# A change to a kernel

A Trainium2 kernel in Tile. Each change is traced through the code before it is run; then its result is given, and at the end why.

## The inputs

From the reference program:

~~~python
D_MODEL = 1024
BATCH = 1
SEQ = 512
DEPTH = 1
MEM_LEN = 256
EPS = 1e-6
SSD_HEADS = 16
SSD_HEAD_DIM = 64
SSD_WIDTH = SSD_HEADS * SSD_HEAD_DIM
SSD_GROUPS = 4
SSD_STATE = 128
CONV_WIDTH = 4
SSD_CHUNK = 128
CONV_CH = SSD_WIDTH + 2 * SSD_GROUPS * SSD_STATE
DA_HEADS = 8
DA_HEAD_DIM = 64
DA_V_DIM = 2 * DA_HEAD_DIM
DA_WIDTH = DA_HEADS * DA_V_DIM
Q_BLOCK = 128
NUM_BUCKETS = 32
MAX_DISTANCE = 128
IN_SIZES = (SSD_WIDTH, CONV_CH, SSD_HEADS, DA_WIDTH, DA_WIDTH, DA_WIDTH)
IN_WIDTH = SSD_WIDTH + CONV_CH + SSD_HEADS + 3 * DA_WIDTH
MIX_WIDTH = SSD_WIDTH + DA_WIDTH
CROSS_HEADS = 4
CROSS_HEAD_DIM = D_MODEL // CROSS_HEADS
D_FF = 2816
kernel_name = 'hymba_ssd_diffattn_macaron_layer'
~~~

The reference program's inputs, by name, type and shape:

~~~text
x: float32 [1, 512, 1024]
mem: float32 [1, 256, 1024]
norm_ffn1_w: float32 [1, 1024]
ffn1_w_in: float32 [1, 1024, 5632]
ffn1_w_out: float32 [1, 2816, 1024]
norm_mix_w: float32 [1, 1024]
w_in_mix: float32 [1, 1024, 6160]
conv_w: float32 [1, 4, 2048]
conv_b: float32 [1, 2048]
dt_bias: float32 [1, 16]
a_log: float32 [1, 16]
d_skip: float32 [1, 16]
ssd_norm_w: float32 [1, 1024]
lambda_q1: float32 [1, 64]
lambda_k1: float32 [1, 64]
lambda_q2: float32 [1, 64]
lambda_k2: float32 [1, 64]
subln_w: float32 [1, 128]
rel_bias: float32 [32, 8]
w_out_mix: float32 [1, 2048, 1024]
norm_cross_w: float32 [1, 1024]
norm_mem_w: float32 [1, 1024]
w_cq: float32 [1, 1024, 1024]
w_ck: float32 [1, 1024, 1024]
w_cv: float32 [1, 1024, 1024]
w_co: float32 [1, 1024, 1024]
norm_ffn2_w: float32 [1, 1024]
ffn2_w_in: float32 [1, 1024, 5632]
ffn2_w_out: float32 [1, 2816, 1024]
norm_final_w: float32 [1024]
~~~

## The kernel

This version passes the check below. Parts that the changes do not touch are left out, as marked.

~~~python
from contextlib import ExitStack, contextmanager
from itertools import chain, islice
import math
import numpy as np
import concourse.bass as bass
import concourse.tile as tile
from concourse import mybir
from concourse.masks import make_identity, make_upper_triangular
F32 = mybir.dt.float32
R32 = mybir.dt.float32r
AF = mybir.ActivationFunctionType
ALU = mybir.AluOpType
AX = mybir.AxisListType
P = 128
T = 512
D = 1024
KT = D // P
NF = 22
MEM = 256
EPS = 1e-6
NPLAIN = 6
THIRDS = ((0, 8), (8, 8), (16, 6))
THIRDS2 = ((0, 6), (6, 8), (14, 8))
NUM_BUCKETS = 32
MAX_DISTANCE = 128
RW = 640
NSLOT = 55
NHALF = 16
LEAD = 4
W = {"h0": 3.4, "hs": 3.3, "hv": 3.0, "hp": 6.75}
W |= {"g0": 8.28, "gc": 0.75, "gx": 0.92, "gb": 2.59, "gs": 0.51, "ga": 4.0, "gd": 6.9, "gy": 0.38, "gq": 11.02, "gn": 6.52}
W |= {"v": 21.8, "c0": 4.97, "cs": 3.0, "ct": 4.82}
SPLIT, AHEAD = 5, 2
MASKED = 8e30
B11, B12, B21, B22 = range(4)
LAMBDA_INIT = 0.8 - 0.6 * math.exp(-0.3 * 0)
C_FFN1, C_MIX, C_CROSS, C_MEM, C_FFN2, C_SSD = (8 * i for i in range(6))
C_CONVB = 48
C_CONVW = 64
C_SUBLN = 128
C_DSKIP = 129
NPAR = 137
class Order:
    def __init__(self):
        self.t = 0.0
        self.dense = []
        self.chains = []
    def add(self, gen):
        self.dense.append(gen)
    def spawn(self, gen, after=0.0):
        self.chains.append([self.t + after, gen])
    def step(self, c):
        try:
            c[0] = self.t + next(c[1])
        except StopIteration:
            self.chains.remove(c)
    def run(self):
        blocked = None
        while self.dense or self.chains:
            ready = [c for c in self.chains if c[0] <= self.t]
            if ready:
                self.step(ready[0])
# ... lines 63 to 74 left out
def body(tc, a, dbg=None):
# ... lines 76 to 78 left out
    cp = ctx.enter_context(tc.tile_pool(name="cp", bufs=1))
    wp = ctx.enter_context(tc.tile_pool(name="wp", bufs=3))
    sp = ctx.enter_context(tc.tile_pool(name="sp", bufs=NSLOT))
    tiny = ctx.enter_context(tc.tile_pool(name="tiny", bufs=6))
    acc_p = ctx.enter_context(tc.tile_pool(name="accp", bufs=4, space=bass.MemoryType.PSUM))
    aux_p = ctx.enter_context(tc.tile_pool(name="auxp", bufs=4, space=bass.MemoryType.PSUM))
    dram = ctx.enter_context(tc.tile_pool(name="dram", bufs=1, space=bass.MemoryType.DRAM))
    uid = [0]
    def nm(s):
        uid[0] += 1
        return f"{s}_{uid[0]}"
    def s2(s, dt=F32, shape=(P, T)):
        if math.prod(shape[1:]) <= T // 2:
            return sp.tile(list(shape), dt, tag="s1", name=nm(s), bufs=NHALF)
        return sp.tile(list(shape), dt, tag="s2", name=nm(s))
    def s4(s):
        return sp.tile([P, 4, T // 2], F32, tag=s, name=nm(s), bufs=1)
    def small(s, n, bufs=None):
        return tiny.tile([P, n], F32, tag=s, name=nm(s), bufs=bufs)
    def acc(s, shape=(P, T)):
        return acc_p.tile(list(shape), F32, tag="acc", name=nm(s))
    def aux(s, shape=(P, T)):
        return aux_p.tile(list(shape), F32, tag="aux", name=nm(s))
    def dump(name, t):
        if dbg and name in dbg:
            nc.sync.dma_start(dbg[name], t.bitcast(F32) if t.dtype == R32 else t)
    last, start, last_sum, recent, newest, newest_mm = [], [], [], [], [], []
    V, S, G = nc.vector, nc.scalar, nc.gpsimd
    od = Order()
    def mm(out, w, x, start, stop):
        od.t += (1 if w.dtype == R32 else 4) * (x.free_size() + 8) / 2400
        newest_mm[:] = [nc.tensor.matmul(out, w, x, start=start, stop=stop).ins]
    def transpose(out, x):
        od.t += 2 * (P + 8) / 2400
        nc.tensor.transpose(out, x, ident)
    def split_into(hi, lo, src, scale=None):
        if scale is None:
            return (
                S.activation(hi, src, AF.Copy),
                V.tensor_tensor(lo, src, hi.bitcast(F32), ALU.subtract),
            )
        return (
            S.activation(hi, src, AF.Copy, scale=scale),
            V.scalar_tensor_tensor(lo, src, scale, hi.bitcast(F32), ALU.mult, ALU.subtract),
        )
    def split(s, src, scale=None, half=False, n=T):
        if half:
            both = s2(s, R32, (P, 2, T // 2))
            hi, lo = both[:, 0], both[:, 1]
        else:
            hi, lo = s2(s + "h", R32, (P, n)), s2(s + "l", R32, (P, n))
        last[:] = [i.ins for i in split_into(hi, lo, src, scale)]
        return hi, lo
    def load_w(src, n=D):
        raw = wp.tile([P, n], F32, tag="wr", name=nm("wr"), bufs=6)
        nc.sync.dma_start(raw, src)
        hi = wp.tile([P, n], R32, tag="wh", name=nm("wh"))
        lo = wp.tile([P, n], R32, tag="wl", name=nm("wl"))
        with ExitStack() as after:
            for i in start:
                after.enter_context(tc.issue_after(i))
            recent[:] = [i.ins for i in split_into(hi, lo, raw)]
        return hi, lo
    @contextmanager
    def behind(ins):
        with ExitStack() as after:
            for i in ins:
                after.enter_context(tc.issue_after(i))
            yield
    H = T // 2
    S1, S2, S3, S4 = "S1", "S2", "S3", "S4"
    def halves(t):
        return t.rearrange("p (f t) -> p f t", f=2)
    def hl(pair, sl):
        return pair[0][:, sl], pair[1][:, sl]
    def sums_of(b11, b21, b22, b12, pair=None):
        return next(r for r in sums_in_steps(b11, b21, b22, b12, pair) if r)
    def sums_in_steps(b11, b21, b22, b12, pair=None):
        s31, s24 = s2("s31"), s2("s24")
        if pair is None:
            V.tensor_tensor(s31[:, :H], b11, b21, ALU.subtract)
            V.tensor_tensor(s31[:, H:], b21, b22, ALU.subtract)
        else:
            V.tensor_tensor(halves(s31), *pair, ALU.subtract)
        V.tensor_tensor(s24[:, :H], s31[:, H:], b11, ALU.subtract)
        V.tensor_tensor(s24[:, H:], s24[:, :H], b12, ALU.add)
        s31 = split("s31", s31)
        yield
        s24 = split("s24", s24)
        lo, hi = slice(0, H), slice(H, T)
        yield {S3: hl(s31, lo), S1: hl(s31, hi), S2: hl(s24, lo), S4: hl(s24, hi)}
    def block_sums(k0, gain, blocks):
        fe, fo = s2("fe"), s2("fo")
        V.tensor_scalar(fe, x[k0], par[:, gain + k0 : gain + k0 + 1], None, ALU.mult)
        V.tensor_scalar(fo, x[k0 + 1], par[:, gain + k0 + 1 : gain + k0 + 2], None, ALU.mult)
        return blocks | sums_of(fe[:, :H], fe[:, H:], fo[:, H:], fo[:, :H])
    def of_halves(even, odd):
        lo, hi = slice(0, H), slice(H, T)
        return {"11": hl(even, lo), "12": hl(odd, lo), "22": hl(odd, hi)}
    def add_product(ps, w, xs, which, first, ks=None):
        wh, wl = w
        n = len(xs)
        for f in range(2):
            out = ps[:, f * H : (f + 1) * H]
            for kp in ks or range(n):
                wc = slice((f * n + kp) * P, (f * n + kp + 1) * P)
                xh, xl = xs[kp][which]
                for j, (a_, b_) in enumerate(((wh, xh), (wh, xl), (wl, xh))):
                    od.t += (H + 32) / 2400
                    newest_mm[:] = [nc.tensor.matmul(out, a_[:, wc], b_, start=first and f == 0 and kp == 0 and j == 0, stop=kp == n - 1 and j == 2, skip_group_check=True).ins]
                yield
    def raw_w(src, *more, n=D):
        raw = wp.tile([P, n], F32, tag="wr", name=nm("wr"), bufs=6)
        nc.sync.dma_start(raw, src)
        for m in more:
            last_sum[:] = [G.dma_start(raw, m, accum_op=ALU.add).ins]
        return raw
    def split_w(raw):
        hi = wp.tile([P, raw.shape[1]], R32, tag="wh", name=nm("wh"))
        lo = wp.tile([P, raw.shape[1]], R32, tag="wl", name=nm("wl"))
        newest[:] = [split_into(hi, lo, raw)[0].ins]
        return hi, lo
    def quad(xs, src, ready, fresh=False):
        b12, b11, b22, b21 = src[0], src[1], src[2], src[3]
        m1 = raw_w(b11)
        if ready:
            t, t2, m2, m7, m3 = raw_w(ready[0]), raw_w(ready[1]), raw_w(b21), raw_w(b12, b22), raw_w(b22)
            t4 = m2
        else:
            t, m3, m2, m7 = raw_w(b12, b11), raw_w(b22), raw_w(b21), raw_w(b12, b22)
            t2 = t4 = t
        a_ps = acc("qa")
        e_ps = acc("qe")
        b_ps = acc("qb")
        w1, w5 = split_w(m1), split_w(t)
        second = list(newest)
        if fresh:
            n = len(xs)
            yield from add_product(a_ps, w1, xs, "11", True, range(n - 1))
            yield from add_product(e_ps, w5, xs, S1, True, range(n - 1))
            yield from add_product(a_ps, w1, xs, "11", False, range(n - 1, n))
            with behind(second):
                S.activation(b_ps, a_ps, AF.Copy)
            yield from add_product(e_ps, w5, xs, S1, False, range(n - 1, n))
        else:
            yield from add_product(a_ps, w1, xs, "11", True)
            with behind(second):
                S.activation(b_ps, a_ps, AF.Copy)
            yield from add_product(e_ps, w5, xs, S1, True)
        p5 = s2("p5")
        S.activation(p5, e_ps, AF.Copy)
        if not ready:
            V.tensor_tensor(t2, t, m3, ALU.add)
        yield from add_product(b_ps, split_w(t2), xs, S2, False)
        if not ready:
            V.tensor_tensor(t4, t2, m2, ALU.add)
        u2 = s2("u2")
        S.activation(u2, b_ps, AF.Copy)
        V.tensor_tensor(e_ps, e_ps, u2, ALU.subtract)
        yield from add_product(a_ps, split_w(m2), xs, "12", False)
        w7 = split_w(m7)
        if ready:
            V.tensor_tensor(t4, t2, m2, ALU.add)
        yield from add_product(b_ps, w7, xs, S3, False)
        c22 = s2("c22")
        V.tensor_tensor(c22, p5, b_ps, ALU.subtract)
        yield from add_product(e_ps, split_w(m3), xs, S4, False)
        yield from add_product(b_ps, split_w(t4), xs, "22", False)
        yield (a_ps, b_ps), (e_ps, c22)
    def mm3(ps, w, x, first, last, wc=slice(None), xc=slice(None)):
        (wh, wl), (xh, xl) = w, x
        mm(ps, wh[:, wc], xh[:, xc], first, False)
        mm(ps, wh[:, wc], xl[:, xc], False, False)
        mm(ps, wl[:, wc], xh[:, xc], False, last)
    def proj(ps, w, xs, ks=None):
        n = len(xs)
        for k in ks or range(n):
            mm3(ps, w, xs[k], k == 0, k == n - 1, wc=slice(k * P, (k + 1) * P))
            yield
    par = cp.tile([P, NPAR], F32, name="par")
    nc.sync.dma_start(par, a["par"])
    x, wa = [], []
    for k in range(KT):
        xk = cp.tile([P, T], F32, name=f"x{k}")
        nc.sync.dma_start(xk, a["xT"][k])
        x.append(xk)
        w = s2("wa")
        nc.sync.dma_start(w, a["f1a"][k])
        wa.append(w)
    ident = cp.tile([P, P], F32, name="ident")
    make_identity(nc, ident)
    ones = cp.tile([P, P], F32, name="ones")
    V.memset(ones, 1.0)
    ones_r = cp.tile([P, P], R32, name="ones_r")
    S.activation(ones_r, ones, AF.Copy)
    for _ in range(7):
        nc.tensor.matmul(acc("init"), ones_r, ones_r[:, None, :].to_broadcast([P, 4, P]), start=True, stop=True)
    mhalf = cp.tile([P, 4], F32, name="mhalf")
    V.memset(mhalf, -0.5)
    euler = cp.tile([P, 1], F32, name="euler")
    V.memset(euler, math.e)
    tri = cp.tile([P, P], F32, name="tri")
    make_upper_triangular(nc, tri, val=1.0)
    triq = cp.tile([P, P], F32, name="triq")
    make_upper_triangular(nc, triq, val=0.25)
    def inv_rms_cols(ps, nb, scale, eps):
        v = small("nv", nb)
        V.tensor_scalar(v, ps, scale, eps, ALU.mult, ALU.add)
        col = small("ncol", nb, bufs=6)
        G.tensor_tensor(col, v, mhalf[:, :nb], ALU.pow)
        return col
    def row_of(col, nb):
        pr = aux("nrow", (P, nb * P))
        with behind(list(newest_mm)):
            for b in range(nb):
                mm(pr[:, b * P : (b + 1) * P], col[:, b : b + 1].to_broadcast([P, P]), ident, True, True)
        return pr
    class Stat:
        def __init__(self, n_tok=T):
            self.n = n_tok
            self.acc = None
            self.row = None
        def add(self, xk):
            if self.acc is None:
                self.acc = s2("nacc", shape=(P, self.n))
                S.activation(self.acc, xk, AF.Square)
            else:
                sq = s2("nsq", shape=(P, self.n))
                S.activation(sq, xk, AF.Square)
                V.tensor_tensor(self.acc, self.acc, sq, ALU.add)
        def finish(self, apart=2.5):
            nb = self.n // P
            ps = aux("nps", (P, nb))
            for b in range(nb):
                mm(ps[:, b : b + 1], self.acc[:, b * P : (b + 1) * P], ones[:, 0:1], True, True)
            self.col = inv_rms_cols(ps, nb, 1.0 / D, EPS)
            yield apart
            pr = row_of(self.col, nb)
            self.row = s2("row", shape=(P, nb * P))
            S.activation(self.row, pr, AF.Copy)
    def make_h(k, c):
        return split("hm", x[k], par[:, c + k : c + k + 1])
    def normed(st, c, dst):
        yield from st.finish()
        hf = {}
        for k in range(KT + 1):
            if k < KT:
                hf[k] = s2("hf")
                V.scalar_tensor_tensor(hf[k], x[k], par[:, c + k : c + k + 1], st.row, ALU.mult, ALU.mult)
            if k > 0:
                dst.append(split("hn", hf.pop(k - 1)))
                yield 1.6
    def gated(pg, pu, row):
        gate = s2("gate")
        V.tensor_tensor(gate, pg, row, ALU.mult)
        S.activation(gate, gate, AF.Silu)
        if pu is not None:
            V.tensor_tensor(gate, pu, gate, ALU.mult)
        return gate
    def ffn_quads(xs, wq, st, nq, made, places, sums=None, fresh=False):
        for q in range(nq):
            for out in quad(xs, next(wq), next(sums) if sums else None, fresh and q == 0):
                if out is None:
                    yield
            gs, us = out
            gate, th = s4("gate"), s4("th")
            for i in range(2):
                row = st.row[:, None, i * H : (i + 1) * H].to_broadcast([P, 2, H])
                V.tensor_tensor(gate[:, 2 * i : 2 * i + 2], halves(gs[i]), row, ALU.mult)
            S.activation(gate, gate, AF.Silu)
            for i in range(2):
                V.tensor_tensor(th[:, places[i]], halves(us[i]), gate[:, 2 * i : 2 * i + 2], ALU.mult)
            made(th)
            yield
    def whole_tiles(g):
        def made(th):
            for f in range(2):
                g.append(split("g", th[:, 2 * f : 2 * f + 2].rearrange("p a b -> p (a b)")))
        return made
    BY_TILE = slice(0, None, 2), slice(1, None, 2)
    BY_BLOCK = slice(0, None, 3), slice(1, 3)
    def block_tiles(g, n):
        def steps(th, blocks, apart):
            b11 = [s2("g11" + p_, R32, (P, H)) for p_ in "hl"]
            split_into(*b11, th[:, 0])
            blocks["11"] = tuple(b11)
            yield apart
            for sums in sums_in_steps(*(th[:, i] for i in range(4)), pair=(th[:, 0:2], th[:, 1:3])):
                blocks |= sums or {}
                yield apart
            raw = split("g", th[:, 2:4].rearrange("p a b -> p (a b)"))
            lo, hi = slice(0, H), slice(H, T)
            blocks |= {"22": hl(raw, lo), "12": hl(raw, hi)}
        def made(th):
            g.append({})
            if len(g) < n:
                od.spawn(steps(th, g[-1], 2.9), 2.9)
            else:
                for _ in steps(th, g[-1], 0.0):
                    pass
        return made
    def ffn_first(h, wa):
        ps = [acc("pa"), aux("pa"), acc("pa"), aux("pa")]
        for k in range(KT):
            for n in range(4):
                mm3(ps[n], wa[k], h[k], k == 0, k == KT - 1, wc=slice(n * P, (n + 1) * P))
            yield
        yield ps[0], ps[2]
        yield ps[1], ps[3]
    def ffn1(h, wa, on_final, at_out):
        row4, xs = None, []
        wq, plain = iter(a["f1q"]), a["f1i"]
        for ti, (_, nf) in enumerate(THIRDS):
            g = []
            nq = nf // 2
            if ti == 0:
                for made in ffn_first(h, wa):
                    if made is None:
                        yield
                    else:
                        g.append(split("g", gated(*made, st1.row)))
                row4 = s2("row4")
                V.tensor_scalar(row4, st1.row, 0.5, None, ALU.mult)
                for n in range(NPLAIN - 2):
                    xs.append(block_sums(2 * n, C_FFN1, of_halves(h[2 * n], h[2 * n + 1])))
                    pg, pu = acc("pg"), acc("pu")
                    yield from proj(pg, load_w(plain[n][0]), h)
                    yield from proj(pu, load_w(plain[n][1]), h)
                    g.append(split("g", gated(pg, pu, st1.row)))
                nq -= NPLAIN // 2
            yield from ffn_quads(xs, wq, st1, nq, whole_tiles(g), BY_TILE)
            at_out(ti)
            for o in range(KT):
                po = acc("po")
                yield from proj(po, load_w(a[f"f1o{ti}"][o], nf * P), g)
                upd = s2("upd")
                V.tensor_tensor(upd, po, row4, ALU.mult)
                V.tensor_tensor(x[o], x[o], upd, ALU.add)
                if ti == len(THIRDS) - 1:
                    on_final(o)
    st1 = Stat()
    h1, wa_s = [], []
    for k in range(KT):
        h1.append(make_h(k, C_FFN1))
        wa_s.append(split("wa", wa[k]))
    start.extend(last)
    with tc.issue_after(start[0]):
        for k in range(KT):
            st1.add(x[k])
    st_mix, h = Stat(), []
    def beside(ti):
        if ti == 1:
            od.spawn(prepare())
            od.spawn(memory_norm())
        elif ti == 2:
            od.spawn(memory_prep(hm))
    def fin1(o):
        st_mix.add(x[o])
        if o == KT - 1:
            od.spawn(normed(st_mix, C_MIX, h), 3.0)
            od.spawn(block_sums_in_dram(), 60.0)
    od.spawn(st1.finish(), 18.0)
    od.add(ffn1(h1, wa_s, fin1, beside))
    nlam = cp.tile([P, 1], F32, name="nlam")
    wsub = cp.tile([P, 1], F32, name="wsub")
    dskh = cp.tile([P, 8], F32, name="dskh")
    rel_d = dram.tile([8, RW], F32, name="rel_d")
    rel_z = dram.tile([8, P, RW + 1], F32, name="rel_z")
    def prepare():
        lamv = cp.tile([P, 4, 64], F32, name="lamv")
        yield 0.0
        nc.sync.dma_start(lamv, a["lam"].partition_broadcast(P))
        lamp = small("lamp", 64, bufs=2)
        lsum = small("lsum", 2, bufs=1)
        for j in range(2):
            V.tensor_tensor(lamp, lamv[:, 2 * j, :], lamv[:, 2 * j + 1, :], ALU.mult)
            V.reduce_sum(lsum[:, j : j + 1], lamp, axis=AX.X)
        lexp = small("lexp", 2, bufs=1)
        G.tensor_tensor(lexp, euler[:, 0:1].to_broadcast([P, 2]), lsum, ALU.pow)
        V.tensor_tensor(nlam, lexp[:, 1:2], lexp[:, 0:1], ALU.subtract)
        V.tensor_scalar(nlam, nlam, -LAMBDA_INIT, None, ALU.add)
        V.tensor_scalar(wsub, par[:, C_SUBLN : C_SUBLN + 1], 1.0 - LAMBDA_INIT, None, ALU.mult)
        V.tensor_scalar(dskh, par[:, C_DSKIP : C_DSKIP + 8], 0.5, None, ALU.mult)
        rel_sb = s2("rel_sb", shape=(NUM_BUCKETS, 8))
        nc.sync.dma_start(rel_sb, a["rel_bias"])
        hot = [s2("hot", shape=(NUM_BUCKETS, H)) for _ in range(2)]
        for i in range(2):
            nc.sync.dma_start(hot[i], a["hot"][:, i * H : (i + 1) * H])
        rel_far = s2("rel_far", shape=(8, RW - T))
        V.memset(rel_far, MASKED)
        nc.gpsimd.dma_start(rel_d[:, T:], rel_far)
        yield 7.5
        prel = aux("prel", (8, T))
        for i in range(2):
            mm(prel[:, i * H : (i + 1) * H], rel_sb, hot[i], True, True)
        for i in range(2):
            S.activation(hot[i][:8], prel[:, i * H : (i + 1) * H], AF.Copy, scale=-8.0)
            nc.gpsimd.dma_start(rel_d[:, i * H : (i + 1) * H], hot[i][:8])
        nc.gpsimd.dma_start(rel_z[:, :, :RW], rel_d[:, None, :].to_broadcast([8, P, RW]))
    def bc_c(t):
        return t[:, None, :].to_broadcast([P, 4, 16])
    def flat(t):
        return t.rearrange("p a b -> p (a b)")
    def col64(s):
        return cp.tile([P, 4, 16], F32, name=s)
    cum, cdec, dend, dth = col64("cum"), col64("cdec"), col64("dend"), col64("dth")
    cum_d = dram.tile([16, T], F32, name="cum_d")
# ... lines 486 to 497 left out
    def steps(pdt):
        dtf = s2("dtf", shape=(32, T))
        S.activation(dtf, pdt, AF.Copy)
        ii = s2("ii", shape=(32, 16))
        nc.gpsimd.dma_start(ii, a["ii"])
        hb = s2("hb", shape=(P, 2, 16))
        nc.gpsimd.dma_start(hb, a["hb"].partition_broadcast(P))
        yield 4.5
        pdk = aux("pdk", (P, 4, 16))
        for c in range(4):
            mm(pdk[:, c, :], dtf[:, c * P : (c + 1) * P], ii, True, True)
        dtr, dta, dtz, dte, dtp, la = (s2("dt", shape=(P, 4, 16)) for _ in range(6))
        V.tensor_tensor(dtr, pdk, bc_c(hb[:, 0]), ALU.add)
        S.activation(dta, dtr, AF.Abs)
        S.activation(dte, dta, AF.Exp, scale=-1.0)
        V.tensor_scalar(dtz, dte, 2.0, None, ALU.add)
        V.reciprocal(dtz, dtz)
        V.tensor_tensor(dtz, dtz, dte, ALU.mult)
        V.tensor_tensor(dte, dtz, dtz, ALU.mult)
        V.tensor_scalar(dtp, dte, 1.0 / 19, None, ALU.mult)
        for n in range(17, 2, -2):
            V.scalar_tensor_tensor(dtp, dtp, 1.0 / n, dte, ALU.add, ALU.mult)
        V.scalar_tensor_tensor(dtp, dtp, 1.0, dtz, ALU.add, ALU.mult)
        V.tensor_scalar(dtr, dtr, 0.0, None, ALU.max)
        V.scalar_tensor_tensor(dtr, dtp, 2.0, dtr, ALU.mult, ALU.add)
        dump("dt", dtr)
        ea = small("ea", 16, bufs=1)
        G.tensor_tensor(ea, euler[:, 0:1].to_broadcast([P, 16]), hb[:, 1], ALU.pow)
        V.scalar_tensor_tensor(la, dtr, -1.0, bc_c(ea), ALU.mult, ALU.mult)
        V.tensor_scalar(dth, dtr, 0.5, None, ALU.mult)
        yield 7.5
        pcum = aux("pcum", (P, 2, 64))
        mm(pcum[:, 0], tri, flat(la), True, True)
        mm(pcum[:, 1], ones, flat(la), True, True)
        V.tensor_copy(flat(cum), pcum[:, 0])
        V.tensor_tensor(flat(dend), pcum[:, 1], flat(cum), ALU.subtract)
        S.activation(flat(cdec), pcum[:, 1], AF.Exp)
        S.activation(dend, dend, AF.Exp)
        V.tensor_scalar(dend, dend, 0.5, None, ALU.mult)
        yield 1.5
        pct = aux("pct", (64, P))
        ct_h = s2("ct_h", shape=(P, 16, 4))
        V.tensor_copy(ct_h, cum.rearrange("p c h -> p h c"))
        transpose(pct, flat(ct_h))
        ct_sb = s2("ct_sb", shape=(64, P))
        V.tensor_copy(ct_sb, pct)
        nc.gpsimd.dma_start(cum_d.rearrange("h (c t) -> (h c) t", t=P), ct_sb)
        for j in range(2):
            decays(0, j)
        dump("cum", cum)
# ... lines 548 to 552 left out
        ps = [acc("pv") for _ in range(4)]
# ... lines 554 to 574 left out
        def scores(i, ps):
            n = P * (i + 1)
            for j, (u, w) in enumerate(((0, 0), (0, 1), (1, 0))):
                for c in range(2):
                    pc = slice(64 * c, 64 * c + 64)
                    mm(ps[c], q[u][pc, i * P : (i + 1) * P], kq[w][pc, :n], j == 0, j == 2)
        def exps(i, ps):
            n = P * (i + 1)
            es[i] = []
            for c in range(2):
                ec = s2("ec", shape=(P, n))
                mn = small("mn", 1, bufs=8)
                V.tensor_tensor_reduce(out=ec[:, :n], in0=ps[c], in1=bias[:, T - n :], scale=0.125, scalar=3e38, op0=ALU.add, op1=ALU.min, accum_out=mn)
                S.activation(ec[:, :n], ec[:, :n], AF.Exp, bias=mn, scale=-1.0, accum_out=sm[c][:, i : i + 1])
                es[i].append(ec)
        def combine(i):
            n = P * (i + 1)
            e = es[i]
            rc = small("rc", 1)
            V.reciprocal(rc, sm[1][:, i : i + 1])
            rl = small("rl", 1)
            V.scalar_tensor_tensor(rl, sm[0][:, i : i + 1], nlam, rc, ALU.mult, ALU.mult)
            V.scalar_tensor_tensor(e[0][:, :n], e[1][:, :n], rl, e[0][:, :n], ALU.mult, ALU.add)
            e.pop()
# ... lines 599 to 614 left out
        part = {2: [p[:, P:] for p in pb], 1: pc, 0: [p[:, :P] for p in pb]}
# ... lines 616 to 633 left out
        po = aux("po")
# ... lines 635 to 638 left out
        of = s2("of")
# ... lines 640 to 653 left out
        on = s2("on", shape=(P, 4, P))
# ... lines 655 to 661 left out
    def out_attn(hg, o0, o1):
        yield lambda: all(y is not None for y in ya[4 * hg : 4 * hg + 4])
        heads = ya[4 * hg : 4 * hg + 4]
        for o in range(o0, o1):
            po = acc("pm")
            yield from proj(po, load_w(a["woa"][hg, o], 4 * P), heads)
            V.tensor_tensor(x[o], x[o], po, ALU.add)
        if o1 == KT:
            ya[4 * hg : 4 * hg + 4] = [None] * 4
    def silu2(src):
        th = s2("th2")
        S.activation(th, src, AF.Tanh, scale=0.5)
        V.scalar_tensor_tensor(th, th, 1.0, src, ALU.add, ALU.mult)
        return th
    def xbc_tile(n, dst):
        ps = acc("pxbc")
# ... lines 678 to 680 left out
        S.activation(y, ps, AF.Identity, bias=par[:, C_CONVB + n : C_CONVB + n + 1], scale=par[:, cw + 3 : cw + 4])
# ... lines 682 to 689 left out
        bc, xs, zs = [], [], []
# ... lines 691 to 700 left out
    def decays(g, j):
        rows_of[g, j], both = [], s4(("gate", "th")[j])
        for hh in range(2):
            r = both[:, 2 * hh : 2 * hh + 2].rearrange("p a (b c) -> p (a b) c", c=P)
            S.dma_start(r.rearrange("p a b -> p (a b)"), cum_d[4 * g + 2 * j + hh : 4 * g + 2 * j + hh + 1].to_broadcast([P, T]))
            rows_of[g, j].append(r)
    def group(g, bt, ct, xs, zs):
        hsl = slice(4 * g, 4 * g + 4)
        def by_head(t):
            return t.rearrange("p c (h e) -> p c h e", e=64)
# ... lines 711 to 751 left out
        st = []
# ... lines 753 to 820 left out
    def memory_tile(k):
        mk = s2("mem", shape=(P, MEM))
        nc.sync.dma_start(mk, a["memT"][k])
        return mk
    def memory_norm():
        mem = [memory_tile(k) for k in range(KT)]
        for mk in mem:
            yield 1.25
            with behind(recent):
                st_mem.add(mk)
        yield 3.0
        yield from st_mem.finish(42.0)
    def memory_prep(dst, apart=2.0):
        mem = [memory_tile(k) for k in range(KT)]
        for k, mk in enumerate(mem):
            with behind(recent):
                dst.append(split("hm", mk, par[:, C_MEM + k : C_MEM + k + 1], True))
            yield apart
# ... lines 839 to 848 left out
    def keys_apart(pairs):
        for ps in pairs:
            kf = s2("ckf", shape=(P, 2, MEM))
            V.tensor_tensor(kf, ps, st_mem.row[:, None, :].to_broadcast([P, 2, MEM]), ALU.mult)
            hi, lo = (s2("ck", R32, (P, 2, MEM)) for _ in range(2))
            split_into(hi, lo, kf)
            ck.extend((hi[:, j], lo[:, j]) for j in range(2))
            yield 2.5
    def memory_values():
        pv = [[acc("pcv") for _ in range(2)] for _ in range(2)]
        def part(k, w, tb, n):
            mm3(pv[tb][n], hm2[k], w, k == 0, k == KT - 1, wc=slice(tb * P, (tb + 1) * P), xc=slice(n * T, (n + 1) * T))
        banks = [(tb, n) for tb in range(2) for n in range(2)]
# ... lines 862 to 874 left out
        hm2.clear()
    def out_proj(src, wts, ready, update, ahead=AHEAD):
        ps = [acc("pm") for _ in range(ahead)]
        ws = [load_w(wts[o]) for o in range(ahead)]
# ... lines 879 to 889 left out
    st_c, h_c = Stat(), []
    def upd_c(o, po):
        V.tensor_tensor(x[o], x[o], po, ALU.add)
        h_c.append(make_h(o, C_CROSS))
        st_c.add(x[o])
        dump(f"x2_{o}", x[o])
        if o == KT - 1:
            h.clear()
            od.spawn(st_c.finish(), 3.0)
    hm, hm2 = [], []
# ... lines 900 to 920 left out
        ps = [acc("pcq") for _ in range(2)]
# ... lines 922 to 929 left out
    def cross(hd, q):
# ... lines 931 to 958 left out
        for j in range(2):
            po = aux("pco")
            f = 2 * hd + j
            for i2 in range(2):
                for kb in range(2):
                    mm3(po[:, i2 * 256 : i2 * 256 + 256], cv[kb][f // 4], pth[i2], kb == 0, kb == 1, wc=slice((f % 4) * P, (f % 4 + 1) * P), xc=slice(kb * 256, kb * 256 + 256))
            oc[f] = split("oc", po)
    st_2, xs_2, half = Stat(), [], {}
    def upd_2(o, po):
        V.tensor_tensor(x[o], x[o], po, ALU.add)
        gain = par[:, C_FFN2 + o : C_FFN2 + o + 1]
        if o % 2:
            h, l = split("hm", x[o], gain)
            half["12"], half["22"] = hl((h, l), slice(0, H)), hl((h, l), slice(H, T))
            xs_2.append(block_sums(o - 1, C_FFN2, dict(half)))
        else:
            half["11"] = [s2("h11" + p_, R32, (P, H)) for p_ in "hl"]
            split_into(*half["11"], x[o][:, :H], gain)
        st_2.add(x[o])
        dump(f"x3_{o}", x[o])
        if o == 4:
            od.spawn((0.5 for _ in turn(0)), 1.0)
        if o == KT - 1:
            od.spawn(st_2.finish(8.0), 5.0)
    for hd in range(4):
        od.add(cross_dense(hd))
    od.add(out_proj(oc, a["wco"], lambda: all(y is not None for y in oc), upd_2))
    def turn(n):
        pt = [aux("pxf") for _ in range(4)]
        for j in range(4):
            for tb in range(4):
                transpose(pt[tb][:, j * P : (j + 1) * P], x[4 * n + j][:, tb * P : (tb + 1) * P])
        for tb in range(4):
            S.activation(x[4 * n + tb], pt[tb], AF.Copy)
            yield
    isum = [[dram.tile([P, D], F32, name=f"isum{g}{t}") for t in range(2)] for g in range(NF // 2)]
    wsum = [[dram.tile([P, nf // 2 * T], F32, name=f"wsum{c}{t}") for t in range(4)] for c, (_, nf) in enumerate(THIRDS2)]
    def block_sums_in_dram():
        jobs = []
        for c, (f0, nf) in enumerate(THIRDS2):
            gs = range(f0 // 2, (f0 + nf) // 2)
            jobs += [(isum[g][0], a["f2q"][g][0], a["f2q"][g][1]) for g in gs]
            jobs += [(isum[g][1], a["f2q"][g][2], isum[g][0]) for g in gs]
            blocks, sums = a[f"f2b{c}"], wsum[c]
            for t, (to, more) in enumerate(((blocks[B12], blocks[B11]), (blocks[B12], blocks[B22]), (blocks[B22], sums[0]), (blocks[B21], sums[2]))):
                for k in range(0, nf // 2 * T, D):
                    ks = slice(k, min(k + D, nf // 2 * T))
                    jobs.append((sums[t][:, ks], to[:, ks], more[:, ks]))
        for n in range(len(jobs) + LEAD):
            if n < len(jobs):
                nc.sync.dma_start(jobs[n][0], jobs[n][1])
                yield 4.5
            if n >= LEAD:
                to, _, more = jobs[n - LEAD]
                G.dma_start(to, more, accum_op=ALU.add, max_dma_last_dim=4 * D)
                yield 8.0
    def out_blocks(c, g, col4, ncol4, last):
        blocks = a[f"f2b{c}"]
        n = len(g)
        parts = [(k, min(k + 2, n)) for k in range(0, n, 2)]
        def fetch(of, part):
            raw = wp.tile([P, (part[1] - part[0]) * T], F32, tag="wr", name=nm("wr"), bufs=6)
            nc.sync.dma_start(raw, of[:, part[0] * T : part[1] * T])
            return raw
        def weights(of, part, raw=None):
            raw = raw or fetch(of, part)
            w = raw.shape[1]
            hi = wp.tile([P, w], R32, tag="wh", name=nm("wh"))
            lo = wp.tile([P, w], R32, tag="wl", name=nm("wl"))
            split_into(hi, lo, raw)
            return hi, lo
        def some(ps, w, which, part, t, first):
            ts = slice(t * P, (t + 1) * P)
            for k in range(*part):
# ... lines 1033 to 1037 left out
                yield
        def product(ps, of, which, first=False):
            for part in parts:
                w = weights(of, part)
                for t in range(2):
                    yield from some(ps[t], w, which, part, t, first)
        def update(tb, half_, src, sign=1, done=True):
            col = (col4 if sign > 0 else ncol4)[:, tb : tb + 1]
            V.scalar_tensor_tensor(x[4 * half_ + tb], src, col, x[4 * half_ + tb], ALU.mult, ALU.add)
            if last is not None and done:
                last[0](tb, half_)
        bank = [acc, aux]
        a_ps = [bank[t]("oa") for t in range(2)]
        e_ps = [bank[t]("oe") for t in range(2)]
# ... lines 1052 to 1054 left out
        sums = wsum[c]
        both = [product(a_ps, blocks[B11], "11", True), product(e_ps, sums[0], S1, True)]
        for _ in parts:
# ... lines 1058 to 1087 left out
        with tc.manual_schedule(engines={mybir.EngineType.DVE, mybir.EngineType.Activation}):
            yield from at_last(parts, blocks, sums, e_ps, b_ps, fetch, weights, some, update, last[1])
    def at_last(parts, blocks, sums, e_ps, b_ps, fetch, weights, some, update, store):
        first, second = parts
        s4, t4 = ([fetch(of, part) for part in parts] for of in (blocks[B22], sums[3]))
        ws = [weights(None, part, raw) for part, raw in zip(parts, s4)]
        wt = [weights(None, first, t4[0])]
        for w, part in zip(ws, parts):
# ... lines 1096 to 1102 left out
        for t in range(2):
            for w, part in zip(wt, parts):
                yield from some(b_ps[t], w, "22", part, t, False)
            update(2 + t, 0, b_ps[t])
            store(1 + t)
        store(3)
    def ffn2():
        wq, in_sums = iter(a["f2q"]), iter(isum)
        col4, ncol4, gain = None, None, []
        sq, root = {}, {}
        def norm(tb, n):
            xt, ss, junk = x[4 * n + tb], small("fss", 1), s2("junk")
            S.activation(junk, xt, AF.Square, accum_out=ss)
            v = small("fv", 1, bufs=6)
            if tb not in sq:
                V.tensor_scalar(v, ss, 1.0 / D, EPS, ALU.mult, ALU.add)
            else:
                V.scalar_tensor_tensor(v, ss, 1.0 / D, sq[tb], ALU.mult, ALU.add)
            V.tensor_tensor(xt, xt, gain[n], ALU.mult)
            if tb not in sq:
                sq[tb] = v
                return
            root[tb] = small("frr", 1)
            G.tensor_tensor(root[tb], v, mhalf[:, 0:1], ALU.pow)
        def store(tb):
            rr = root[tb]
            S.activation(x[tb], x[tb], AF.Copy, scale=rr)
            V.tensor_scalar(x[4 + tb], x[4 + tb], rr, None, ALU.mult)
            nc.sync.dma_start(a["out"][tb][:, T:], x[4 + tb])
            (nc.sync if tb < 3 else S).dma_start(a["out"][tb][:, :T], x[tb])
        for c, (_, nf) in enumerate(THIRDS2):
            g = []
            yield from ffn_quads(xs_2, wq, st_2, nf // 2, block_tiles(g, nf // 2), BY_BLOCK, in_sums, c == 0)
            if c == 0:
                col4 = small("col4", 4, bufs=1)
                ncol4 = small("ncol4", 4, bufs=1)
                V.tensor_scalar(col4, st_2.col, 0.5, None, ALU.mult)
                V.tensor_scalar(ncol4, st_2.col, -0.5, None, ALU.mult)
            at_end = c == len(THIRDS2) - 1
            if at_end:
                for n in range(2):
                    gain.append(s2("gain"))
                    G.dma_start(gain[n], a["final"][n].partition_broadcast(P))
            yield from out_blocks(c, g, col4, ncol4, (norm, store) if at_end else None)
    od.add(turn(1))
    od.add(ffn2())
    od.run()
    ctx.close()
def rel_buckets():
    n = np.arange(T - 1, -1, -1)
    max_exact = NUM_BUCKETS // 2
    nf = np.maximum(n, 1).astype(np.float32)
    large = max_exact + (
        np.log(nf / np.float32(max_exact)) / np.float32(math.log(MAX_DISTANCE / max_exact)) * np.float32(NUM_BUCKETS - max_exact)
    ).astype(np.int32)
    bucket = np.where(n < max_exact, n, np.minimum(large, NUM_BUCKETS - 1))
    return (np.arange(NUM_BUCKETS)[:, None] == bucket[None, :]).astype(np.float32)
def layout(i):
    def tiles(w):
        k, n = w.shape
        return np.ascontiguousarray(w.reshape(k // P, P, n // P, P).transpose(2, 1, 0, 3).reshape(n // P, P, k))
    def cols(v):
        return v.reshape(-1, P).T
    d = {}
    d["xT"] = np.ascontiguousarray(i["x"][0].T).reshape(KT, P, T)
    d["memT"] = np.ascontiguousarray(i["mem"][0].T).reshape(KT, P, MEM)
    for n, s in (("1", "ffn1"), ("2", "ffn2")):
        wi = tiles(i[f"{s}_w_in"][0]).reshape(2 * NF, P, KT // 2, 2, P)
        f0 = NPLAIN if n == "1" else 0
        quads = [
            np.stack([wi[u + f : u + f + 2, :, :, k].transpose(1, 0, 2, 3).reshape(P, D) for k in range(2) for u in (NF, 0)])
            for f in range(f0, NF, 2)
        ]
        d[f"f{n}q"] = np.stack(quads)
        if n == "1":
            d["f1i"] = wi.reshape(2, NF, P, D)[:, 2:NPLAIN].swapaxes(0, 1).copy()
        wo = i[f"{s}_w_out"][0]
        for t, (f0, nf) in enumerate(THIRDS if n == "1" else THIRDS2):
            part = wo[f0 * P : (f0 + nf) * P]
            if n == "1":
                d[f"f1o{t}"] = tiles(part)
            else:
                part = part.reshape(nf // 2, 2, P, 2, T).transpose(1, 3, 2, 0, 4)
                d[f"f2b{t}"] = np.ascontiguousarray(part).reshape(4, P, nf // 2 * T)
    wm = i["w_in_mix"][0]
    d["wz"] = tiles(wm[:, 0:1024])
    d["wxbc"] = tiles(wm[:, 1024:3072])
    d["wdt"] = np.ascontiguousarray(wm[:, 3072:3088].reshape(KT, P, 16).transpose(1, 0, 2))
    d["wq"] = tiles(wm[:, 3088:4112])
    d["wk"] = tiles(wm[:, 4112:5136])
    wv = wm[:, 5136:6160].reshape(4, 2, P, 2, T).transpose(3, 0, 2, 1, 4)
    d["wv"] = np.ascontiguousarray(wv).reshape(2, 4, P, 2 * T)
    wo = i["w_out_mix"][0]
    d["wos"] = tiles(wo[0:1024])
    d["woa"] = np.stack([tiles(wo[1024:1536]), tiles(wo[1536:2048])])
    for n in ("q", "k", "o"):
        d[f"wc{n}"] = tiles(i[f"w_c{n}"][0])
    d["wcv"] = np.ascontiguousarray(i["w_cv"][0].reshape(KT, P, D))
    par = [cols(i[n].reshape(-1)) for n in ("norm_ffn1_w", "norm_mix_w", "norm_cross_w", "norm_mem_w", "norm_ffn2_w", "ssd_norm_w", "conv_b")]
    par.append(i["conv_w"][0].reshape(4, 16, P).transpose(2, 1, 0).reshape(P, 64))
    par.append(cols(i["subln_w"].reshape(-1)))
    par.append(np.repeat(i["d_skip"][0].reshape(8, 2), 64, axis=1).T)
    w1 = i["ffn1_w_in"][0].reshape(KT, P, 2, NF * P)
    d["f1a"] = np.ascontiguousarray(w1[:, :, :, : 2 * P]).reshape(KT, P, 4 * P)
    d["par"] = np.ascontiguousarray(np.concatenate(par, axis=1))
    d["final"] = np.ascontiguousarray(i["norm_final_w"].reshape(2, T))
    d["lam"] = np.stack([i[n][0] for n in ("lambda_q1", "lambda_k1", "lambda_q2", "lambda_k2")])
    d["hb"] = np.stack([i["dt_bias"][0], i["a_log"][0]])
    d["rel_bias"] = np.ascontiguousarray(i["rel_bias"])
    d["hot"] = rel_buckets()
    d["ii"] = np.concatenate([np.eye(16, dtype=np.float32)] * 2)
    return d
def kernel(**inputs):
# ... lines 1216 to 1219 left out
    for name, v in layout({k: np.asarray(v) for k, v in inputs.items()}).items():
        arrays[f"in_{name}"] = v
        aps[name] = nc.dram_tensor(f"in_{name}", v.shape, mybir.dt.from_np(v.dtype), kind="ExternalInput").ap()
    aps["out"] = nc.dram_tensor("out", (4, P, D), F32, kind="ExternalOutput").ap()
# ... lines 1224 to 1228 left out
~~~

## The check

Each version is built for the chip and then run in the instruction-level simulator with its race detector on. The run must end, and the outputs must be finite and agree with the reference within bounds. A version can fail by a data race, a semaphore race, a deadlock, NaN or inf, wrong values, a read of memory that it has not written, or a refusal by the build. The simulator fills memory that was never written with NaN and refuses most reads of bytes that still belong to an earlier tile. Tile gives a tile its slot at its first write; tiles of one tag take their slots in the order in which the code first writes them, while other ready work may be reordered; a deadlock over slots is found when the kernel is built.

## Change 1, to the kernel above

~~~diff
--- before.py
+++ after.py
@@ -19,13 +19,12 @@
 MEM = 256
 EPS = 1e-6
 NPLAIN = 6
-THIRDS = ((0, 8), (8, 8), (16, 6))
-THIRDS2 = ((0, 6), (6, 8), (14, 8))
+THIRDS = ((0, 6), (6, 8), (14, 8))
 NUM_BUCKETS = 32
 MAX_DISTANCE = 128
 RW = 640
-NSLOT = 55
-NHALF = 16
+NSLOT = 53
+NHALF = 20
 LEAD = 4
 W = {"h0": 3.4, "hs": 3.3, "hv": 3.0, "hp": 6.75}
 W |= {"g0": 8.28, "gc": 0.75, "gx": 0.92, "gb": 2.59, "gs": 0.51, "ga": 4.0, "gd": 6.9, "gy": 0.38, "gq": 11.02, "gn": 6.52}
@@ -160,9 +159,13 @@
             V.tensor_tensor(s31[:, H:], b21, b22, ALU.subtract)
         else:
             V.tensor_tensor(halves(s31), *pair, ALU.subtract)
-        V.tensor_tensor(s24[:, :H], s31[:, H:], b11, ALU.subtract)
+        raw = s31
+        if pair is not None:
+            s31 = split("s31", raw)
+        V.tensor_tensor(s24[:, :H], raw[:, H:], b11, ALU.subtract)
         V.tensor_tensor(s24[:, H:], s24[:, :H], b12, ALU.add)
-        s31 = split("s31", s31)
+        if pair is None:
+            s31 = split("s31", raw)
         yield
         s24 = split("s24", s24)
         lo, hi = slice(0, H), slice(H, T)
@@ -172,13 +175,19 @@
         V.tensor_scalar(fe, x[k0], par[:, gain + k0 : gain + k0 + 1], None, ALU.mult)
         V.tensor_scalar(fo, x[k0 + 1], par[:, gain + k0 + 1 : gain + k0 + 2], None, ALU.mult)
         return blocks | sums_of(fe[:, :H], fe[:, H:], fo[:, H:], fo[:, :H])
-    def of_halves(even, odd):
-        lo, hi = slice(0, H), slice(H, T)
-        return {"11": hl(even, lo), "12": hl(odd, lo), "22": hl(odd, hi)}
-    def add_product(ps, w, xs, which, first, ks=None):
+    def normed_blocks(k0, c, row):
+        fe, fo = s2("fe"), s2("fo")
+        for k, f in ((k0, fe), (k0 + 1, fo)):
+            V.scalar_tensor_tensor(f, x[k], par[:, c + k : c + k + 1], row, ALU.mult, ALU.mult)
+        b11 = [s2("h11" + p_, R32, (P, H)) for p_ in "hl"]
+        split_into(*b11, fe[:, :H])
+        odd = split("hn", fo)
+        blocks = {"11": tuple(b11), "12": hl(odd, slice(0, H)), "22": hl(odd, slice(H, T))}
+        return blocks | sums_of(fe[:, :H], fe[:, H:], fo[:, H:], fo[:, :H])
+    def add_product(ps, w, xs, which, first, ks=None, fs=range(2)):
         wh, wl = w
         n = len(xs)
-        for f in range(2):
+        for f in fs:
             out = ps[:, f * H : (f + 1) * H]
             for kp in ks or range(n):
                 wc = slice((f * n + kp) * P, (f * n + kp + 1) * P)
@@ -198,7 +207,7 @@
         lo = wp.tile([P, raw.shape[1]], R32, tag="wl", name=nm("wl"))
         newest[:] = [split_into(hi, lo, raw)[0].ins]
         return hi, lo
-    def quad(xs, src, ready, fresh=False):
+    def quad(xs, src, ready, fresh=False, last=False):
         b12, b11, b22, b21 = src[0], src[1], src[2], src[3]
         m1 = raw_w(b11)
         if ready:
@@ -242,8 +251,11 @@
         yield from add_product(b_ps, w7, xs, S3, False)
         c22 = s2("c22")
         V.tensor_tensor(c22, p5, b_ps, ALU.subtract)
-        yield from add_product(e_ps, split_w(m3), xs, S4, False)
+        w3 = split_w(m3)
+        yield from add_product(e_ps, w3, xs, S4, False, fs=range(1 if last else 2))
         yield from add_product(b_ps, split_w(t4), xs, "22", False)
+        if last:
+            yield from add_product(e_ps, w3, xs, S4, False, fs=range(1, 2))
         yield (a_ps, b_ps), (e_ps, c22)
     def mm3(ps, w, x, first, last, wc=slice(None), xc=slice(None)):
         (wh, wl), (xh, xl) = w, x
@@ -258,8 +270,9 @@
     par = cp.tile([P, NPAR], F32, name="par")
     nc.sync.dma_start(par, a["par"])
     x, wa = [], []
+    x2 = [cp.tile([P, 2, T], F32, name=f"x{k}") for k in range(KT // 2)]
     for k in range(KT):
-        xk = cp.tile([P, T], F32, name=f"x{k}")
+        xk = x2[k // 2][:, k % 2]
         nc.sync.dma_start(xk, a["xT"][k])
         x.append(xk)
         w = s2("wa")
@@ -337,25 +350,27 @@
         return gate
     def ffn_quads(xs, wq, st, nq, made, places, sums=None, fresh=False):
         for q in range(nq):
-            for out in quad(xs, next(wq), next(sums) if sums else None, fresh and q == 0):
+            for out in quad(xs, next(wq), next(sums) if sums else None, fresh and q == 0, q == nq - 1):
                 if out is None:
                     yield
             gs, us = out
             gate, th = s4("gate"), s4("th")
             for i in range(2):
-                row = st.row[:, None, i * H : (i + 1) * H].to_broadcast([P, 2, H])
-                V.tensor_tensor(gate[:, 2 * i : 2 * i + 2], halves(gs[i]), row, ALU.mult)
-            S.activation(gate, gate, AF.Silu)
-            for i in range(2):
-                V.tensor_tensor(th[:, places[i]], halves(us[i]), gate[:, 2 * i : 2 * i + 2], ALU.mult)
+                z = gate[:, 2 * i : 2 * i + 2]
+                if st is None:
+                    S.activation(z, halves(gs[i]), AF.Silu)
+                else:
+                    ti = slice(i * H, (i + 1) * H)
+                    V.tensor_tensor(z, halves(gs[i]), st.row[:, None, ti].to_broadcast([P, 2, H]), ALU.mult)
+                    S.activation(z, z, AF.Silu)
+                up = halves(us[i])
+                if i == 0 and q == nq - 1:
+                    for f in range(2):
+                        V.scalar_tensor_tensor(th[:, 3 * f], up[:, f], 0.5, z[:, f], ALU.mult, ALU.mult)
+                else:
+                    V.scalar_tensor_tensor(th[:, places[i]], up, 0.5, z, ALU.mult, ALU.mult)
             made(th)
             yield
-    def whole_tiles(g):
-        def made(th):
-            for f in range(2):
-                g.append(split("g", th[:, 2 * f : 2 * f + 2].rearrange("p a b -> p (a b)")))
-        return made
-    BY_TILE = slice(0, None, 2), slice(1, None, 2)
     BY_BLOCK = slice(0, None, 3), slice(1, 3)
     def block_tiles(g, n):
         def steps(th, blocks, apart):
@@ -386,36 +401,51 @@
         yield ps[0], ps[2]
         yield ps[1], ps[3]
     def ffn1(h, wa, on_final, at_out):
-        row4, xs = None, []
+        xs, g = [], []
         wq, plain = iter(a["f1q"]), a["f1i"]
-        for ti, (_, nf) in enumerate(THIRDS):
+        def block_tiles_of_x():
+            for n in range(KT // 2):
+                xs.append(normed_blocks(2 * n, C_FFN1, st1.row))
+                yield 14.0
+        for made in ffn_first(h, wa):
+            if made is None:
+                yield
+            else:
+                g.append(split("g", gated(*made, st1.row)))
+        row4 = s2("row4")
+        V.tensor_scalar(row4, st1.row, 0.5, None, ALU.mult)
+        for n in range(NPLAIN - 2):
+            if n == 0:
+                od.spawn(block_tiles_of_x())
+            elif n == 3:
+                od.spawn(prepare())
+            pg, pu = acc("pg"), acc("pu")
+            yield from proj(pg, load_w(plain[n][0]), h)
+            yield from proj(pu, load_w(plain[n][1]), h)
+            g.append(split("g", gated(pg, pu, st1.row)))
+        at_out(0)
+        for o in range(KT):
+            po = acc("po")
+            yield from proj(po, load_w(a["f1o0"][o], NPLAIN * P), g)
+            upd = s2("upd")
+            V.tensor_tensor(upd, po, row4, ALU.mult)
+            V.tensor_tensor(x[o], x[o], upd, ALU.add)
+        yield lambda: len(xs) == KT // 2
+        for ti in range(1, len(THIRDS)):
             g = []
-            nq = nf // 2
-            if ti == 0:
-                for made in ffn_first(h, wa):
-                    if made is None:
+            n = THIRDS[ti][1] // 2
+            yield from ffn_quads(xs, wq, None, n, block_tiles(g, n), BY_BLOCK)
+            at_out(ti)
+            for q in range(2):
+                for out in quad(g, a[f"f1o{ti}"][q], None, q == 0):
+                    if out is None:
                         yield
-                    else:
-                        g.append(split("g", gated(*made, st1.row)))
-                row4 = s2("row4")
-                V.tensor_scalar(row4, st1.row, 0.5, None, ALU.mult)
-                for n in range(NPLAIN - 2):
-                    xs.append(block_sums(2 * n, C_FFN1, of_halves(h[2 * n], h[2 * n + 1])))
-                    pg, pu = acc("pg"), acc("pu")
-                    yield from proj(pg, load_w(plain[n][0]), h)
-                    yield from proj(pu, load_w(plain[n][1]), h)
-                    g.append(split("g", gated(pg, pu, st1.row)))
-                nq -= NPLAIN // 2
-            yield from ffn_quads(xs, wq, st1, nq, whole_tiles(g), BY_TILE)
-            at_out(ti)
-            for o in range(KT):
-                po = acc("po")
-                yield from proj(po, load_w(a[f"f1o{ti}"][o], nf * P), g)
-                upd = s2("upd")
-                V.tensor_tensor(upd, po, row4, ALU.mult)
-                V.tensor_tensor(x[o], x[o], upd, ALU.add)
+                for j, i in ((0, 0), (1, 1), (1, 0), (0, 1)):
+                    xo = x2[2 * q + j][:, :, i * H : (i + 1) * H]
+                    V.tensor_tensor(xo, xo, halves(out[j][i]), ALU.add)
                 if ti == len(THIRDS) - 1:
-                    on_final(o)
+                    for o in (2, 3, 0, 1):
+                        on_final(4 * q + o)
     st1 = Stat()
     h1, wa_s = [], []
     for k in range(KT):
@@ -427,14 +457,13 @@
             st1.add(x[k])
     st_mix, h = Stat(), []
     def beside(ti):
-        if ti == 1:
-            od.spawn(prepare())
+        if ti == 0:
             od.spawn(memory_norm())
         elif ti == 2:
-            od.spawn(memory_prep(hm))
+            od.spawn(memory_prep(hm, 2.5), 10.0)
     def fin1(o):
         st_mix.add(x[o])
-        if o == KT - 1:
+        if o == KT - 3:
             od.spawn(normed(st_mix, C_MIX, h), 3.0)
             od.spawn(block_sums_in_dram(), 60.0)
     od.spawn(st1.finish(), 18.0)
@@ -992,10 +1021,10 @@
             S.activation(x[4 * n + tb], pt[tb], AF.Copy)
             yield
     isum = [[dram.tile([P, D], F32, name=f"isum{g}{t}") for t in range(2)] for g in range(NF // 2)]
-    wsum = [[dram.tile([P, nf // 2 * T], F32, name=f"wsum{c}{t}") for t in range(4)] for c, (_, nf) in enumerate(THIRDS2)]
+    wsum = [[dram.tile([P, nf // 2 * T], F32, name=f"wsum{c}{t}") for t in range(4)] for c, (_, nf) in enumerate(THIRDS)]
     def block_sums_in_dram():
         jobs = []
-        for c, (f0, nf) in enumerate(THIRDS2):
+        for c, (f0, nf) in enumerate(THIRDS):
             gs = range(f0 // 2, (f0 + nf) // 2)
             jobs += [(isum[g][0], a["f2q"][g][0], a["f2q"][g][1]) for g in gs]
             jobs += [(isum[g][1], a["f2q"][g][2], isum[g][0]) for g in gs]
@@ -1130,15 +1159,15 @@
             V.tensor_scalar(x[4 + tb], x[4 + tb], rr, None, ALU.mult)
             nc.sync.dma_start(a["out"][tb][:, T:], x[4 + tb])
             (nc.sync if tb < 3 else S).dma_start(a["out"][tb][:, :T], x[tb])
-        for c, (_, nf) in enumerate(THIRDS2):
+        for c, (_, nf) in enumerate(THIRDS):
             g = []
             yield from ffn_quads(xs_2, wq, st_2, nf // 2, block_tiles(g, nf // 2), BY_BLOCK, in_sums, c == 0)
             if c == 0:
                 col4 = small("col4", 4, bufs=1)
                 ncol4 = small("ncol4", 4, bufs=1)
-                V.tensor_scalar(col4, st_2.col, 0.5, None, ALU.mult)
-                V.tensor_scalar(ncol4, st_2.col, -0.5, None, ALU.mult)
-            at_end = c == len(THIRDS2) - 1
+                V.tensor_copy(col4, st_2.col)
+                V.tensor_scalar(ncol4, st_2.col, -1.0, None, ALU.mult)
+            at_end = c == len(THIRDS) - 1
             if at_end:
                 for n in range(2):
                     gain.append(s2("gain"))
@@ -1177,10 +1206,15 @@
         if n == "1":
             d["f1i"] = wi.reshape(2, NF, P, D)[:, 2:NPLAIN].swapaxes(0, 1).copy()
         wo = i[f"{s}_w_out"][0]
-        for t, (f0, nf) in enumerate(THIRDS if n == "1" else THIRDS2):
+        for t, (f0, nf) in enumerate(THIRDS):
             part = wo[f0 * P : (f0 + nf) * P]
-            if n == "1":
-                d[f"f1o{t}"] = tiles(part)
+            if n == "1" and t == 0:
+                d["f1o0"] = tiles(part)
+            elif n == "1":
+                o = tiles(part).reshape(KT, P, nf // 2, 2, P)
+                d[f"f1o{t}"] = np.stack(
+                    [np.stack([o[q + u : q + u + 2, :, :, k].transpose(1, 0, 2, 3).reshape(P, nf * P) for k in range(2) for u in (2, 0)]) for q in (0, 4)]
+                )
             else:
                 part = part.reshape(nf // 2, 2, P, 2, T).transpose(1, 3, 2, 0, 4)
                 d[f"f2b{t}"] = np.ascontiguousarray(part).reshape(4, P, nf // 2 * T)
~~~

### Trace

1. The diff in order.
   - Constants: one `THIRDS = ((0,6),(6,8),(14,8))`; tag `s2` goes 55 to 53 slots, tag `s1` 16 to 20.
   - `sums_in_steps`: with `pair`, s31 is split before s24 is formed.
   - `of_halves` goes; `normed_blocks` comes (tags s2, s1).
   - `add_product` takes `fs`; `quad` takes `last`, which defers f=1 of S4 on `e_ps`.
   - `x2`: four [P,2,T] tiles, with `x[k]` as views.
   - `ffn_quads`: `st` may be None, and 0.5 is folded into `th`. `whole_tiles` and `BY_TILE` go.
   - `ffn1`: six plain tiles, then two stages of block products for both input and output.
   - `beside` and `fin1`: new spawn times, final index KT-3.
   - `col4`/`ncol4` lose their 0.5; layout of `f1o1` and `f1o2` changes.

2. SBUF bytes. Before: 55·2 KiB + 16·1 KiB = 126 KiB per partition. After: 53·2 + 20·1 = 126 KiB. `x2` holds 4·4 KiB, as eight 2 KiB tiles did. There is no growth.

3. Counts of work. `f1q` starts at f0=NPLAIN=6 and steps by 2 to 20, giving 8 quads. The stages take 8//2 + 8//2 = 8. Plain `g` gets 2 from `ffn_first` and 4 from the loop, 6 in all; `f1o0` has rows of 768 = `NPLAIN * P`. These agree.

4. Does the `f1o` layout match `quad`? `tiles(part)` is (8,P,1024), reshaped (8,P,4,2,P). Each entry is `o[q+u : q+u+2, :, :, k]` transposed to (P,2,4,P), width 1024. Column `(f*n+kp)*P` with n=4 picks output f, pair kp. Entry order is (k0,u2),(k0,u0),(k1,u2),(k1,u0), which is b12,b11,b22,b21 as in `f1q`, where the second output group is NF. `raw_w` makes [P,1024]. Results are `(a_ps,b_ps)` for outputs 4q,4q+1 and `(e_ps,c22)` for 4q+2,4q+3. `x2[2 * q + j][:, :, i * H : (i + 1) * H]` names tile 4q+2j+f and token half i. Match.

5. Do the operand blocks match? `th` with BY_BLOCK: i=0 fills slots 0 and 3 (even and odd tile, first half), i=1 fills 1 and 2. `block_tiles` passes them as b11,b21,b22,b12, and "12" is slot 3, the odd tile's first half. In `normed_blocks`, "11" is fe first half, "12" fo first half, "22" fo second half, with sums from (fe lo, fe hi, fo hi, fo lo). The last-quad branch writes `th[:, 3 * f]` from `up[:, f]` and `z[:, f]`: slots 0 and 3 again.

6. Scale. Stages 1 and 2 of ffn1 use normalised xs, so gate and up need no row; 0.5 sits in `th`, and the output is added bare. The plain stage keeps `row4 = 0.5*row`. In ffn2, 0.5 moved from `col4` into `th`, and `ncol4` is -1 times the column. Each path has exactly one 0.5.

7. Can `normed_blocks` read an `x` already updated by the plain output? The chain is spawned at n=0, time T0. One pg/pu pair costs 48·520/2400 = 10.4, four cost 41.6. Steps fall near T0+0.7, 15, 29 and 44. The first `x[0]` add is near T0+45.5. Block 3 reads x[6],x[7], whose first add comes at 41.6+7·3.9, about 69. Blocks 0 to 2 are traced before any add. `st1.row` already exists, since `gated` used it. The middle lines of `run` are left out; the margin is about 25 units even if it steps one chain at a time. The following `yield lambda: len(xs) == KT // 2` guards the length too.

8. Full slots, counted as tiles whose last use is traced later.
   - Block 2 at T0+29: h1 16, g 8, xs 12, two rows, ten of its own: 48.
   - During the projections of n=3: 16+10+18+2 = 46.
   - Block 3: h1 is finished in trace: 12+18+2+10 = 42.
   - Stage 1, fourth g block: xs 24, g 18, then s31, s24 and six split tiles: 50.
   - Stage 1 output: 48 plus two of p5, u2, c22 = 50.
   - Stage 2 output: xs is dead; g 24, hm 8, three temporaries and the `st_mix` tiles stay below 40.
   - ffn2: xs_2 24, g 24, three temporaries: 51.

   All are within 53. The attention stages are partly left out and their peak cannot be formed.

9. Half slots. h11 8 + g11 8 = 16 through stages 1 and 2, plus `st_mem` acc or row: 18 of 20. At `at_out(0)`: h11 6 to 8, eight mem tiles, nacc and nsq: 18. `prepare` was spawned at about T0+31.2 and its second part comes 7.5 later, about 39.6, so the uses that free `hot` are traced before the mem tiles at 41.6. `memory_prep` starts 10 after `at_out(2)`: xs h11 dead, g11 8, mem 8, row 1 = 17. With only 16 slots the first case would have been too small; 20 covers it.

10. Weight slots. In a last quad, `w3` and `split_w(t4)` are both live: 2 of 3 in `wh` and `wl`. The next `w1` takes the third, and `w5` waits for one whose matmuls are already traced. Raw tiles are 5 of 6 without `ready`, 6 of 6 with it. No cycle.

11. PSUM bits. `b_ps` is seeded by ScalarE and then accumulated with no start flag. The Trainium skill (PSUM) says such a matmul adds only where the bit is set, and ScalarE writes do not change bits. The seven `init` matmuls cover all four acc banks over 512 columns; pa, pg, pu, po and every qa, qe, qb cover both halves by their end. So the bits are set whichever bank `b_ps` gets in ffn1. Deferring f=1 of S4 uses no start flag: nothing is cleared, and `e_ps` is read only after the yield. Before ffn2, `out_proj` serves eight outputs through four banks; its middle lines are left out.

12. Is `c22 = p5 - b_ps` still before the "22" product? Yes: it is traced before `w3`, and Tile orders the accumulate behind that read. The final adds read one PSUM operand each (a_ps, e_ps, b_ps) or SBUF c22. `scalar_tensor_tensor` has PSUM `up` with SBUF `z`, or two SBUF inputs starting at partition 0. GpSimd touches no PSUM here.

13. `on_final` runs 2,3,0,1,6,7,4,5. KT-3 = 5 is the last call, so `normed` and `block_sums_in_dram` start after all eight sums. In an output quad the `last` parameter is a bool local to `quad`; `split` still uses the outer list.

14. `x[k]` is a [P,512] view, and the printed uses slice it in two dimensions. Tile tracks accesses to the pair tile, so the pair adds, `st_mix.add`, `turn` and the stores stay ordered. In `behind(recent)` for `memory_prep`, `recent` is an old load, a harmless edge.

15. Forecast. No printed line yields a fault. The riskiest new access is block 3 of `normed_blocks` reading x[6],x[7] while the plain output updates x. It is closed by its emission near T0+44, before the add in turn o=6. What remains open is the 53-slot limit in the left-out attention stages. A pass is expected.

Verdict before the run: it passes the check (chance of passing: 83 in 100).

### Result

The version passed the check. It also gave the right result on a Trainium2 chip.

## Why change 1 passed

A near version deadlocked:

~~~text
DeadlockException: Deadlock detected!
Tile rel_sb_359_2045 (needed by I-2046, InstDMACopy from kernel.py::474) is waiting for a slot of tag 's1' of pool 'sp' (bufs=16); all of that tag's slots are held by g11h_235_1285, g11h_272_1535, g11h_309_1785, g11h_334_1984, g11l_236_1286, g11l_273_1536, g11l_310_1786, g11l_335_1985, h11_148_765, h11_149_766, h11_150_769, h11_151_770, h11_152_773, h11_153_774, h11_154_777, h11_155_778.
If the tiles on a line above must be live at the same time, raise bufs= for their tag or give some of them another tag.
  line 1240, in kernel: with tile.TileContext(nc) as tc:
~~~

From that version to this one (the hunks that bear on the fault; 11 others are left out):

~~~diff
--- before.py
+++ after.py
@@ -24,6 +24,6 @@
 MAX_DISTANCE = 128
 RW = 640
-NSLOT = 55
-NHALF = 16
+NSLOT = 53
+NHALF = 20
 LEAD = 4
 W = {"h0": 3.4, "hs": 3.3, "hv": 3.0, "hp": 6.75}
@@ -390,15 +416,12 @@
         V.tensor_scalar(row4, st1.row, 0.5, None, ALU.mult)
         for n in range(NPLAIN - 2):
-            xs.append(block_sums(2 * n, C_FFN1, of_halves(h[2 * n], h[2 * n + 1])))
+            if n == 0:
+                od.spawn(block_tiles_of_x())
+            elif n == 3:
+                od.spawn(prepare())
             pg, pu = acc("pg"), acc("pu")
             yield from proj(pg, load_w(plain[n][0]), h)
             yield from proj(pu, load_w(plain[n][1]), h)
             g.append(split("g", gated(pg, pu, st1.row)))
-        for n in range(KT // 2):
-            alone = tuple(s2("h11", R32, (P, H)) for _ in range(2))
-            for to, at in zip(alone, xs[n]["11"]):
-                S.activation(to, at.bitcast(F32), AF.Copy)
-            xs[n]["11"] = alone
-            h[2 * n] = h[2 * n + 1] = None
         at_out(0)
         for o in range(KT):
@@ -439,12 +458,11 @@
     st_mix, h = Stat(), []
     def beside(ti):
-        if ti == 1:
-            od.spawn(prepare())
+        if ti == 0:
             od.spawn(memory_norm())
         elif ti == 2:
-            od.spawn(memory_prep(hm))
+            od.spawn(memory_prep(hm, 2.5), 10.0)
     def fin1(o):
         st_mix.add(x[o])
-        if o == KT - 1:
+        if o == KT - 3:
             od.spawn(normed(st_mix, C_MIX, h), 3.0)
             od.spawn(block_sums_in_dram(), 60.0)
~~~

The place that failed is tag `s1`. In the near version `at_out(1)` spawned `prepare()` after the stage 1 quads were written and before the output quads. The message lists 16 holders of `bufs=16`: four `g11h`, four `g11l` and eight `h11`. The output quads still had to read the g11 tiles, and stage 2 the h11 tiles, so `rel_sb` found no slot. Likely those later reads were queued behind work that waits on `rel_sb`; the message here names only `rel_sb` as waiting.

Three edits bear most on tag `s1`. `elif n == 3: od.spawn(prepare())` moves `rel_sb`, `hot` and `rel_far` into the plain stage, before any g11 tile exists. There at most 8 h11 plus 4 tiles are needed. `beside` also moves `memory_norm()` from `ti == 1` to `ti == 0`, so its eight mem tiles no longer come on top of 8 h11 and 8 g11, where even 20 slots would not hold them. `NHALF = 20` then leaves room for the one `st_mem` tile (acc, later row) beside 8 h11 and 8 g11, 17 in all. `NSLOT = 53` pays for it: 53·2 + 20·1 = 126 KiB, the same as 55·2 + 16·1.

The rule, that a tag with every slot held by tiles still to be read blocks the next tile, comes from the message and the stated slot order. No version with only some of the three edits is run.

The trace in hindsight. Step 9 decided it: it counted `s1` and placed `prepare` before the memory tiles. Its counts are partly false. "16 through stages 1 and 2, plus `st_mem` acc or row: 18 of 20" is 17, since acc or row is one tile. At `at_out(0)`, "nacc and nsq: 18" is at most 17: `mem[0]` has its last read traced before `nsq` is made. "With only 16 slots the first case would have been too small" still holds for stages 1 and 2, since 17 exceeds 16. The step also never asked what `prepare` at `at_out(1)` would have done.

The pass settles the doubt left in steps 8 and 15 about 53 slots in left-out attention lines. The timing in step 7 rested on partly left-out `run`.

To carry over. When a change makes block operands live across several stages, count each slot tag at every spawned helper's first tile, with all operands that later quads still read, and check both the helper's new place and the tag's `bufs`.
